# A change to a kernel

A Trainium2 kernel in Tile. Each change is traced through the code before it is run; then its result is given, and at the end why.

## The inputs

From the reference program:

~~~python
D_MODEL = 1024
BATCH = 1
SEQ = 1024
DEPTH = 1
N_META = 16
BLOCK = 128
PAD_FRONT = BLOCK - N_META
WINDOW = 128
A_HEADS = 4
A_QK_DIM = 64
A_V_DIM = 2 * A_QK_DIM
A_WIDTH = A_HEADS * A_V_DIM
B_HEADS = 8
B_KV_HEADS = 2
B_GROUP = B_HEADS // B_KV_HEADS
B_HEAD_DIM = 64
B_WIDTH = B_HEADS * B_HEAD_DIM
B_KV_WIDTH = B_KV_HEADS * B_HEAD_DIM
N_BUCKETS = 32
MAX_DISTANCE = 128
N_BIAS_HEADS = A_HEADS + B_HEADS
EPS = 1e-6
NEG = -1e30
COLS = [A_HEADS * 2 * A_QK_DIM, A_HEADS * 2 * A_QK_DIM, A_WIDTH, A_WIDTH,
        B_WIDTH, B_KV_WIDTH, B_KV_WIDTH, B_WIDTH, D_MODEL, D_MODEL]
SPLITS = [int(v) for v in np.cumsum(COLS)[:-1]]
D_IN = int(sum(COLS))
kernel_name = "hybrid_diffattn_swa_gated_encoder"
_drawn_inputs = setup_inputs
def setup_inputs(seed: int = 0) -> dict:
    key = jax.random.key(seed)
    ks = jax.random.split(key, 20)
    f32 = jnp.float32
    nrm = lambda k, shape, s: jax.random.normal(k, shape, f32) * s
    return {
        "x": nrm(ks[0], (BATCH, SEQ, D_MODEL), 1.0),
        "meta_tokens": nrm(ks[1], (N_META, D_MODEL), 1.0),
        "rel_bias": nrm(ks[2], (N_BUCKETS, N_BIAS_HEADS), 0.5),
        "pre_norm_g": 1.0 + nrm(ks[3], (DEPTH, D_MODEL), 0.01),
        "w_in": nrm(ks[4], (DEPTH, D_MODEL, D_IN), D_MODEL ** -0.5),
        "b_in": nrm(ks[5], (DEPTH, D_IN), 0.01),
        "lambda_q1": nrm(ks[6], (DEPTH, A_QK_DIM), 0.1),
        "lambda_k1": nrm(ks[7], (DEPTH, A_QK_DIM), 0.1),
        "lambda_q2": nrm(ks[8], (DEPTH, A_QK_DIM), 0.1),
        "lambda_k2": nrm(ks[9], (DEPTH, A_QK_DIM), 0.1),
        "subln_g": 1.0 + nrm(ks[10], (DEPTH, A_V_DIM), 0.01),
        "sink": nrm(ks[11], (DEPTH, B_HEADS), 0.5),
        "w_out_a": nrm(ks[12], (DEPTH, A_WIDTH, D_MODEL), A_WIDTH ** -0.5),
        "w_out_b": nrm(ks[13], (DEPTH, B_WIDTH, D_MODEL), B_WIDTH ** -0.5),
        "w_out": nrm(ks[14], (DEPTH, D_MODEL, D_MODEL), D_MODEL ** -0.5),
        "post_norm_g": 1.0 + nrm(ks[15], (DEPTH, D_MODEL), 0.01),
    }
def setup_inputs(seed=0):
    import zlib
    import numpy as np
    out = dict(_drawn_inputs(seed))
    spreads = {}
    factors = {'pre_norm_g': 3.955,
     'lambda_q1': 2.953,
     'lambda_k2': 8.0,
     'subln_g': 42.779,
     'sink': 64.0,
     'post_norm_g': 46.146,
     'b_in': 4.591}
    for name, (base, spread) in spreads.items():
        noise = np.random.default_rng([zlib.crc32(name.encode()), seed]).standard_normal(out[name].shape)
        drawn = base * np.exp(spread * noise) if base else spread * noise
        out[name] = __import__('jax').numpy.asarray(drawn.astype(out[name].dtype))
    for name, factor in factors.items():
        out[name] = (out[name] * factor).astype(out[name].dtype)
    return out
~~~

## The kernel

This version passes the check below.

~~~python
import math
from contextlib import ExitStack
from functools import partial
import numpy as np
import concourse.bass as bass
import concourse.tile as tile
from concourse import mybir
from concourse.masks import make_identity
F32 = mybir.dt.float32
F32R = mybir.dt.float32r
AF = mybir.ActivationFunctionType
ALU = mybir.AluOpType
AX = mybir.AxisListType
P = 128
D = 1024
KC = D // P
T = 1024
MT = 16
C = MT + T
SPLIT = MT + 512
NB = T // P
HA = 4
EPS = 1e-6
LAM_INIT = 0.2
NEG = -1e30
QA, KA, VA, ZA, QB, KB, VB, ZB, GA, GB = 0, 512, 1024, 1536, 2048, 2560, 2688, 2816, 3328, 4352
DIN = 5376
NBIN = DIN // P
LA = 2064
LB = 512
LT = LA + LB
UW = 1936
KCH = ((0, 264), (264, 264), (528, 512))
KCH4 = ((0, 264), (264, 264), (528, 256), (784, 256))
QCH = ((16, 512), (528, 512))
SCH = ((0, 348), (348, 346), (694, 346))
BIG = 3.0e38
AHEAD = 3
def _t5_bucket(rel):
    edges = (8, 12, 16, 23, 32, 46, 64, 91)
    n = abs(rel)
    if n < 8:
        b = n
    else:
        b = 7 + sum(n >= e for e in edges)
    return b + (16 if rel > 0 else 0)
def _onehot():
    m = np.zeros((33, LT), np.float32)
    for t in range(LA - 1):
        m[_t5_bucket(t - 1039), t] = 1.0
    for t in range(LB - 1):
        rel = t - 255
        if abs(rel) <= 128:
            m[_t5_bucket(rel), LA + t] = 1.0
        else:
            m[32, LA + t] = NEG
    return m
def build(tc, ins, out, dbg=None, stop=None):
    with ExitStack() as ctx:
        _body(ctx, tc, ins, out, dbg or {}, stop)
def _body(ctx, tc, A, out, dbg, stop):
    nc = tc.nc
    pe, act, dve, pool, sp = nc.tensor, nc.scalar, nc.vector, nc.gpsimd, nc.sync
    PS = bass.MemoryType.PSUM
    const = ctx.enter_context(tc.tile_pool(name="const", bufs=1))
    dram = ctx.enter_context(tc.tile_pool(name="dram", bufs=1, space=bass.MemoryType.DRAM))
    psmm = ctx.enter_context(tc.tile_pool(name="psmm", bufs=2, space=PS))
    hpool = ctx.enter_context(tc.tile_pool(name="hpool", bufs=1))
    wpool = ctx.enter_context(tc.tile_pool(name="wpool", bufs=2))
    ident = const.tile([P, P], F32, name="ident")
    make_identity(nc, ident)
    epst = const.tile([P, 1], F32, name="epst")
    pool.memset(epst, EPS)
    eps4 = const.tile([P, 1], F32, name="eps4")
    pool.memset(eps4, 4 * EPS)
    binT = const.tile([P, NBIN], F32, name="binT")
    neglam = const.tile([P, 1], F32, name="neglam")
    nsink = const.tile([P, 8], F32, name="nsink")
    gsub = const.tile([P, 1], F32, name="gsub")
    tab_d = dram.tile([12, LT], F32, name="tab_d")
    ta_d = [dram.tile([P, LA], F32, name=f"ta_d{h}") for h in range(HA)]
    tb_d = [dram.tile([2, P, LB], F32, name=f"tb_d{c}") for c in range(4)]
    ob_d = dram.tile([4, P, T], F32, name="ob_d")
    oa_d = dram.tile([4, P, T], F32, name="oa_d")
    zb_d = dram.tile([4, P, T], F32, name="zb_d")
    hn = [[hpool.tile([P, KC, SPLIT if t == 0 else T // 2], F32R, name=f"hn{p}{t}") for t in range(2)]
          for p in range(2)]
    def hslice(part, k, st, n):
        t = 0 if st < SPLIT else 1
        o = st - t * SPLIT
        return hn[part][t][:, k, o:o + n]
    def ld(o, i):
        return sp.dma_start(o, i)
    def load_w(src, kc=KC, into=None, whole=None):
        v = src.rearrange("(k p) c -> p k c", p=P)
        his, los = into or ([], [])
        if whole is not None:
            ld(whole, v)
        for k in range(0, kc, 2):
            if k % 4 == 0 and not into:
                his.append(wpool.tile([P, 4, P], F32R, tag="wh", name="wh", bufs=4))
                los.append(wpool.tile([P, 4, P], F32R, tag="wl", name="wl", bufs=4))
            o = slice(k % 4, k % 4 + 2)
            hi, lo = his[k // 4][:, o], los[k // 4][:, o]
            if whole is None:
                raw = wpool.tile([P, 2, P], F32, tag="wr", name="wr", bufs=3)
                ld(raw, v[:, k:k + 2])
            else:
                raw = whole[:, k:k + 2]
            pool.tensor_scalar(hi, raw, 1.0, 1.0, ALU.mult, ALU.mult)
            pool.tensor_tensor(lo, raw, hi, ALU.subtract)
        return his, los
    def proj(col, chunks, evac, w=None, room=lambda: psmm.tile([P, 512], F32, tag="mm", name="mm")):
        hi, lo = w or load_w(A["w_in"][0, :, col:col + P])
        for st, n in chunks:
            ps = room()
            i = 0
            for w, part in ((hi, 0), (hi, 1), (lo, 0)):
                for k in range(KC):
                    pe.matmul(ps[:, :n], lhsT=w[k // 4][:, k % 4, :], rhs=hslice(part, k, st, n),
                              start=(i == 0), stop=(i == 3 * KC - 1))
                    i += 1
                yield
            with tc.high_priority(100):
                evac(ps, st, n, binT[:, col // P:col // P + 1])
            yield
    def rstd(ss, st, n=P):
        act.activation(st[:n, 0:1], ss, AF.Sqrt, scale=4.0 / D, bias=eps4[:n])
        dve.tensor_scalar(st[:n, 3:4], ss, -4.0 / D, -4.0 * EPS, ALU.mult, ALU.add)
        dve.reciprocal(st[:n, 1:2], st[:n, 0:1])
        dve.scalar_tensor_tensor(st[:n, 4:5], st[:n, 1:2], st[:n, 3:4], st[:n, 1:2], ALU.mult, ALU.mult)
        dve.scalar_tensor_tensor(st[:n, 2:3], st[:n, 4:5], 3.0, st[:n, 1:2], ALU.add, ALU.mult)
        return st[:n, 2:3]
    def run(*gens):
        for g in gens:
            for _ in g:
                pass
    cA = ExitStack()
    sbp = cA.enter_context(tc.tile_pool(name="sbp", bufs=2, side="right", reuse_waits="tile"))
    psT = cA.enter_context(tc.tile_pool(name="psT", bufs=2, space=PS))
    psV = cA.enter_context(tc.tile_pool(name="psV", bufs=1, space=PS))
    psS = cA.enter_context(tc.tile_pool(name="psS", bufs=3, space=PS))
    def kt():
        return [sbp.tile([P, 2, C], F32R, tag="K", name="K", bufs=4) for _ in range(2)]
    def vt():
        return [sbp.tile([P, 9, P], F32R, tag="V", name="V", bufs=4) for _ in range(2)]
    def qt():
        return sbp.tile([P, 2, T], F32R, tag="Q", name="Q", bufs=2)
    KB_ = kt()
    VB_ = vt()
    xts = {}
    def load_x(b):
        xt = sbp.tile([P, D], F32, tag=("sb", "oT")[b % 5 > 2], name="xt", bufs=(3, 2)[b % 5 > 2])
        if b < 0:
            ld(xt[:MT], A["meta_tokens"])
        else:
            ld(xt, A["x"][0, b * P:(b + 1) * P, :])
        xts[b] = xt
    tc.keep_in_program_order(act.preload_act_table_set("sqrt_and_others"))
    order = [0, 1, -1, 2, 3, 4, 5, 6, 7]
    load_x(0)
    load_x(1)
    gb = sbp.tile([P, D], F32, tag="Q", name="gb", bufs=2)
    ld(gb, A["pre_norm_g"].partition_broadcast(P).rearrange("p o d -> p (o d)"))
    load_x(-1)
    bin_raw = sbp.tile([NBIN, P], F32, tag="am", name="bin_raw", bufs=1)
    pool.dma_start(bin_raw, A["b_in"].rearrange("o (c p) -> (o c) p", p=P))
    rb = const.tile([33, 12], F32, name="rb")
    rbs = const.tile([33, 2, 12], F32R, name="rbs")
    pool.memset(rb[32:33], 1.0)
    pool.dma_start(rb[:32], A["rel_bias"])
    oh = [sbp.tile([33, LT // 2], F32, tag="U", name="oh") for _ in range(2)]
    for j in range(2):
        pool.dma_start(oh[j], A["onehot"][:, j * (LT // 2):(j + 1) * (LT // 2)])
    pins = {}
    def pinned(eng, ins):
        if eng in pins:
            tc.add_manual_dep(ins.ins, pins[eng].ins.name, mybir.DependencyInfo(
                mybir.DependencyClass.NoSync, mybir.DependencyReason.DATA), reason="norm first")
    xss = {}
    def norm_block(b):
        n = MT if b < 0 else P
        xt = xts.pop(b)
        xs = sbp.tile([P, D], F32, tag=("ah", "al")[b % 2], name="xs")
        st = sbp.tile([P, 8], F32, tag="st", name="st", bufs=9)
        pins[act] = act.activation(xs[:n], xt[:n], AF.Square, accum_out=st[:n, 5:6])
        r = rstd(st[:n, 5:6], st, n)
        pins[dve] = dve.scalar_tensor_tensor(xs[:n], xt[:n], r, gb[:n], ALU.mult, ALU.mult)
        xss[b] = xs
    def turn_block(b):
        n = MT if b < 0 else P
        xs = xss.pop(b)
        t = 0 if b < 4 else 1
        o = 0 if b < 0 else (MT + b * P - t * SPLIT)
        for h in range(2):
            pt = (psT, psS)[h].tile([P, 4, P], F32, tag=("pT", "s")[h], name="pt")
            for k in range(4):
                kk = h * 4 + k
                pe.transpose(out=pt[:, k, :n], in_=xs[:n, kk * P:(kk + 1) * P], identity=ident[:n, :n])
            hi = hn[0][t][:, h * 4:h * 4 + 4, o:o + n]
            lo = hn[1][t][:, h * 4:h * 4 + 4, o:o + n]
            act.activation(hi, pt[:, :, :n], AF.Copy)
            dve.tensor_tensor(lo, pt[:, :, :n], hi, ALU.subtract)
    half = LT // 2
    hots = []
    def prepare():
        dve.tensor_copy(rbs[:, 0], rb)
        dve.tensor_tensor(rbs[:, 1], rb, rbs[:, 0], ALU.subtract)
        for j in range(2):
            hot = sbp.tile([33, half], F32R, tag="K", name="hot", bufs=4)
            pool.tensor_scalar(hot, oh[j], 1.0, 1.0, ALU.mult, ALU.mult)
            hots.append(hot)
    def tables():
        for j in range(2):
            hot = hots[j]
            tab = sbp.tile([12, half], F32, tag="U", name="tab")
            for s in range(0, half, 512):
                w = min(512, half - s)
                pb = psS.tile([P, 512], F32, tag="s", name="pb")
                for x in range(2):
                    pe.matmul(pb[:12, :w], lhsT=rbs[:, x], rhs=hot[:, s:s + w], start=(x == 0), stop=(x == 1))
                act.activation(tab[:, s:s + w], pb[:12, :w], AF.Copy, scale=8.0)
            act.dma_start(tab_d[:, j * half:(j + 1) * half], tab)
        b_copy(0)
        b_copy(1)
    def b_copy(c):
        r = tab_d[HA + 2 * c:HA + 2 * c + 2, LA:]
        act.dma_start(tb_d[c], bass.AP(r.tensor, r.offset, [[LT, 2], [0, P], [1, LB]]))
    def a_copy(h):
        r = tab_d[h, :LA]
        act.dma_start(ta_d[h], bass.AP(r.tensor, r.offset, [[0, P], [1, LA]]))
    onesm = const.tile([P, P], F32, name="onesm")
    pool.memset(onesm, 1.0 / P)
    def q_proj(col, Q, w=None):
        def evac(ps, st, n, b):
            o = st - MT
            act.activation(Q[:64, 0, o:o + n], ps[:64, :n], AF.Identity, bias=b[:64])
            act.activation(Q[64:, 1, o:o + n], ps[64:, :n], AF.Identity, bias=b[64:])
            dve.scalar_tensor_tensor(Q[64:, 0, o:o + n], ps[:64, :n], b[:64], Q[:64, 0, o:o + n],
                                     ALU.add, ALU.subtract)
            dve.scalar_tensor_tensor(Q[:64, 1, o:o + n], ps[64:, :n], b[64:], Q[64:, 1, o:o + n],
                                     ALU.add, ALU.subtract)
        yield from proj(col, QCH, evac, w)
    def k_proj(col, KH, KL, w=None):
        def evac(ps, st, n, b):
            for m in range(2):
                r = slice(64 * m, 64 * m + 64)
                hi = KH[r, m, st:st + n]
                x = act.activation(hi, ps[r, :n], AF.Identity, bias=b[r])
                y = dve.scalar_tensor_tensor(KL[r, m, st:st + n], ps[r, :n], b[r], hi, ALU.add, ALU.subtract)
                if w is not None:
                    pinned(act, x)
                    pinned(dve, y)
        yield from proj(col, KCH if w is None else KCH4, evac, w)
        for X in (KH, KL):
            Xf = X.bitcast(F32)
            act.dma_start(Xf[64:, 0], Xf[:64, 0])
            act.dma_start(Xf[:64, 1], Xf[64:, 1])
        yield
    def v_proj(col, put, w=None):
        vT = sbp.tile([P, C], F32, tag="oT", name="vT")
        def evac(ps, st, n, b):
            x = act.activation(vT[:, st:st + n], ps[:, :n], AF.Identity, bias=b)
            if w is not None:
                pinned(act, x)
        yield from proj(col, KCH if w is None else KCH4, evac, w)
        for b0, nb, rows in ((0, 4, P), (4, 4, P), (8, 1, MT)):
            pt = psT.tile([P, 4, P], F32, tag="pT", name="pT")
            for j in range(nb):
                o = 0 if b0 == 8 else MT + (b0 + j) * P
                pe.transpose(out=pt[:rows, j, :], in_=vT[:, o:o + rows], identity=ident)
            put(pt[:rows, :nb], b0, nb, rows)
            yield
    def put_a(VH, VL):
        def put(pt, b0, nb, rows):
            hi = VH[:rows, b0:b0 + nb]
            act.activation(hi, pt, AF.Copy)
            dve.tensor_tensor(VL[:rows, b0:b0 + nb], pt, hi, ALU.subtract)
        return put
    def put_b(VB):
        def put(pt, b0, nb, rows):
            for g in range(2):
                src = pt[:, :, 64 * g:64 * g + 64]
                hi = VB[g][:rows, b0:b0 + nb, :64]
                act.activation(hi, src, AF.Copy)
                dve.tensor_tensor(VB[g][:rows, b0:b0 + nb, 64:], src, hi, ALU.subtract)
        return put
    def take(gens, n):
        while n > 0 and gens:
            try:
                next(gens[0])
                n -= 1
            except StopIteration:
                gens.pop(0)
    def b_table(c):
        TB = sbp.tile([P, 2, 384], F32, tag="U", name="TB")
        ld(TB, bass.AP(tb_d[c].tensor, tb_d[c].offset + 127, [[LB - 1, P], [P * LB, 2], [1, 384]]))
        return TB
    def b_scores(c, i, Q, KH, KL, TB):
        g = c // 2
        k0, j0 = (0, 112) if i == 0 else (128 * i - 112, 0)
        W = min(384 - j0, C - k0)
        sb = sbp.tile([P, 2, 388], F32, tag="sb", name="sb", bufs=3)
        st = sbp.tile([P, 8], F32, tag="st", name="st", bufs=9)
        pool.tensor_copy(sb[:, :, 0], nsink[:, 2 * c:2 * c + 2])
        for j in range(2):
            s = psS.tile([P, 512], F32, tag="s", name="s")[:, :W]
            q = Q[:, j, i * P:(i + 1) * P]
            pe.matmul(s, lhsT=q, rhs=KH[:, g, k0:k0 + W], start=True, stop=False)
            pe.matmul(s, lhsT=q, rhs=KL[:, g, k0:k0 + W], start=False, stop=True)
            dve.tensor_tensor_reduce(out=sb[:, j, 1:W + 1], in0=s, in1=TB[:, j, j0:j0 + W], scale=-0.125,
                                     scalar=nsink[:, 2 * c + j:2 * c + j + 1], op0=ALU.add, op1=ALU.min,
                                     accum_out=st[:, j:j + 1])
            act.activation(sb[:, j, :W + 1], sb[:, j, :W + 1], AF.Exp, bias=st[:, j:j + 1], scale=-1.0,
                           accum_out=st[:, 2 + j:3 + j])
        dve.reciprocal(st[:, 4:6], st[:, 2:4])
        for j in range(2):
            pool.tensor_scalar(sb[:, j, 1:W + 1], sb[:, j, 1:W + 1], st[:, 4 + j:5 + j], 1.0, ALU.mult, ALU.mult)
        return sb
    def b_trans(i, sb):
        ah = sbp.tile([P, 4, 256], F32R, tag="ah", name="ah")
        al = sbp.tile([P, 4, 256], F32R, tag="al", name="al")
        if i == 0:
            blocks = ((17, P, 0), (17 + P, P, 1), (1, MT, 8))
        else:
            blocks = tuple((1 + P * j, P, i - 1 + j) for j in range(3 if i < NB - 1 else 2))
        for x in range(0, len(blocks), 2):
            pt = psT.tile([P, 2, 256], F32, tag="pT", name="pT")
            sub = blocks[x:x + 2]
            for y, (o, rows, _) in enumerate(sub):
                for j in range(2):
                    pe.transpose(out=pt[:rows, y, j * P:(j + 1) * P], in_=sb[:, j, o:o + rows], identity=ident)
            rows, n = sub[0][1], len(sub)
            act.activation(ah[:rows, x:x + n], pt[:rows, :n], AF.Copy)
            dve.tensor_tensor(al[:rows, x:x + n], pt[:rows, :n], ah[:rows, x:x + n], ALU.subtract)
        return ah, al, blocks
    def b_values(i, ah, al, blocks, VB, ob):
        pv = psV.tile([P, 512], F32, tag="pv", name="pv")
        n, last = 0, 2 * len(blocks) - 1
        for a in (ah, al):
            for x, (_, rows, blk) in enumerate(blocks):
                pe.matmul(pv[:, :256], lhsT=VB[:rows, blk, :], rhs=a[:rows, x, :], start=(n == 0), stop=(n == last))
                n += 1
        t = sbp.tile([P, 256], F32, tag="sq", name="bt", bufs=1)[:64]
        act.activation(t, pv[64:, :256], AF.Copy)
        for j in range(2):
            dve.tensor_tensor(ob[64 * j:64 * j + 64, i * P:(i + 1) * P], pv[:64, j * P:(j + 1) * P],
                              t[:, j * P:(j + 1) * P], ALU.add)
    def wtiles(tag):
        parts = [sbp.tile([P, KC, P], F32R, tag="V", name=tag, bufs=4) for _ in range(2)]
        return [[x[:, 4 * j:4 * j + 4] for j in range(2)] for x in parts]
    def whole():
        return sbp.tile([P, KC, P], F32, tag="K", name="wraw", bufs=4)
    W3 = [load_w(A["w_in"][0, :, KB:KB + P], whole=whole())]
    load_x(2)
    W3.append(load_w(A["w_in"][0, :, VB:VB + P], whole=whole()))
    load_x(3)
    Q = qt()
    first = []
    for j, b in enumerate(order):
        with tc.high_priority(150):
            for x in order[:AHEAD] if j == 0 else order[j + AHEAD - 1:j + AHEAD]:
                norm_block(x)
            turn_block(b)
        if j == 0:
            pb = psV.tile([P, 512], F32, tag="pv", name="pb")
            pe.transpose(out=pb[:, :NBIN], in_=bin_raw, identity=ident[:NBIN, :NBIN])
            dve.tensor_copy(binT, pb[:, :NBIN])
        if j + 5 < len(order):
            load_x(order[j + 5])
        if j == 2:
            first = [k_proj(KB, *KB_, w=W3[0]), v_proj(VB, put_b(VB_), w=W3[1])]
        if j == 6:
            lam4 = sbp.tile([P, 4, 64], F32, tag="r0", name="lam4", bufs=1)
            for m, n in enumerate(("lambda_q1", "lambda_k1", "lambda_q2", "lambda_k2")):
                ld(lam4[:, m], A[n].partition_broadcast(P).rearrange("p o d -> p (o d)"))
            ld(nsink, A["sink"].partition_broadcast(P).rearrange("p o d -> p (o d)"))
            ld(gsub, A["subln_g"].rearrange("o p -> p o"))
            dve.tensor_scalar(nsink, nsink, -1.0, None, ALU.mult)
            dve.tensor_scalar(gsub, gsub, -0.5 * (1.0 - LAM_INIT), None, ALU.mult)
            lj = sbp.tile([P, 64], F32, tag="sq", name="lj", bufs=1)
            ls = const.tile([P, 2], F32, name="ls")
            for m in range(2):
                dve.tensor_tensor(lj, lam4[:, 2 * m], lam4[:, 2 * m + 1], ALU.mult)
                dve.tensor_reduce(ls[:, m:m + 1], lj, AX.X, ALU.add)
        if j == 2:
            prepare()
        if j == 4:
            tables()
        if b == -1:
            W3.append(load_w(A["w_in"][0, :, QB:QB + P], into=wtiles("wq")))
            first.append(q_proj(QB, Q, W3[2]))
        if b == -1 or b > 1 and b % 2:
            for x, g in enumerate(first):
                if x < 2 or b in (3, 7):
                    for _ in range(4):
                        next(g)
    tc.keep_in_program_order(act.preload_act_table_set("natural_log_exp_and_others"))
    tc.keep_in_program_order(act.activation(ls, ls, AF.Exp))
    dve.tensor_tensor(neglam, ls[:, 1:2], ls[:, 0:1], ALU.subtract)
    dve.tensor_scalar(neglam, neglam, -LAM_INIT, None, ALU.add)
    TB = b_table(0)
    run(*first)
    KA_, VA_, QA_ = kt(), vt(), None
    late = []
    def flush(n=0):
        while len(late) > n:
            late.pop(0)()
    def b_step(i, sb, VB, ob, c):
        x = b_trans(i, sb)
        def values():
            b_values(i, *x, VB, ob)
            if i == NB - 1:
                act.dma_start(ob_d[c], ob)
        late.append(values)
    prev = None
    if True:
        for c in range(4):
            fill = []
            if c < 3:
                Qn = qt()
                TBn = b_table(c + 1)
                fill.append(q_proj(QB + P * (c + 1), Qn))
            else:
                QA_ = qt()
                fill.append(q_proj(QA, QA_))
            if c == 0:
                fill.append(v_proj(VA, put_a(*VA_)))
            if c == 2:
                fill.append(k_proj(KA, *KA_))
            steps = {0: 24, 1: 8, 2: 21, 3: 8}[c]
            ob = sbp.tile([P, T], F32, tag="oT", name="ob")
            if c < 2:
                b_copy(c + 2)
            else:
                a_copy(c - 2)
            for i in range(NB):
                cur = b_scores(c, i, Q, *KB_, TB)
                take(fill, (steps + NB - 1) // NB // 2)
                flush(1)
                if prev is not None:
                    prev()
                prev = partial(b_step, i, cur, VB_[c // 2], ob, c)
                take(fill, (steps + NB - 1) // NB - (steps + NB - 1) // NB // 2)
            run(*fill)
            if c < 3:
                Q, TB = Qn, TBn
    if stop == "B":
        cA.close()
        return
    def a_table(h):
        U = sbp.tile([P, UW], F32, tag="U", name="U")
        ld(U, bass.AP(ta_d[h].tensor, ta_d[h].offset + 127, [[LA - 1, P], [1, UW]]))
        return U
    def a_scores(i, Q, KH, KL, U, fill):
        st = sbp.tile([P, 8], F32, tag="st", name="st", bufs=9)
        sbs = []
        for m in range(2):
            q = Q[:, m, i * P:(i + 1) * P]
            sb = sbp.tile([P, C], F32, tag="sb", name="sb", bufs=3)
            u0 = 896 - P * i
            lim = BIG
            for o, n in SCH:
                s = psS.tile([P, 512], F32, tag="s", name="s")[:, :n]
                pe.matmul(s, lhsT=q, rhs=KH[:, m, o:o + n], start=True, stop=False)
                pe.matmul(s, lhsT=q, rhs=KL[:, m, o:o + n], start=False, stop=True)
                dve.tensor_tensor_reduce(out=sb[:, o:o + n], in0=s, in1=U[:, u0 + o:u0 + o + n], scale=-0.125,
                                         scalar=lim, op0=ALU.add, op1=ALU.min, accum_out=st[:, m:m + 1])
                lim = st[:, m:m + 1]
            act.activation(sb, sb, AF.Exp, bias=st[:, m:m + 1], scale=-1.0, accum_out=st[:, 2 + m:3 + m])
            if m == 0:
                take(fill, 1)
            sbs.append(sb)
        dve.reciprocal(st[:, 4:6], st[:, 2:4])
        dve.tensor_tensor(st[:, 6:7], st[:, 5:6], neglam, ALU.mult)
        pool.tensor_scalar(sbs[1], sbs[1], st[:, 6:7], 1.0, ALU.mult, ALU.mult)
        dve.scalar_tensor_tensor(sbs[0], sbs[0], st[:, 4:5], sbs[1], ALU.mult, ALU.add)
        return sbs[0]
    def a_trans(i, sb, box):
        if i % 2 == 0:
            box[:] = [sbp.tile([P, 4, 256], F32R, tag=t, name=t) for t in ("ah", "ah", "al", "al")]
            box.append(sbp.tile([MT, 2, 256], F32R, tag="am", name="am", bufs=1))
        h0, h1, l0, l1, am = box
        r = slice((i % 2) * P, (i % 2) * P + P)
        pt = psT.tile([P, 512], F32, tag="pT", name="pT")
        pe.transpose(out=pt[:MT, :P], in_=sb[:, :MT], identity=ident)
        act.activation(am[:, 0, r], pt[:MT, :P], AF.Copy)
        dve.tensor_tensor(am[:, 1, r], pt[:MT, :P], am[:, 0, r], ALU.subtract)
        for x, (hi, lo) in enumerate(((h0, l0), (h1, l1))):
            pt = psT.tile([P, 4, P], F32, tag="pT", name="pT")
            for j in range(4):
                o = MT + (4 * x + j) * P
                pe.transpose(out=pt[:, j], in_=sb[:, o:o + P], identity=ident)
            act.activation(hi[:, :, r], pt, AF.Copy)
            dve.tensor_tensor(lo[:, :, r], pt, hi[:, :, r], ALU.subtract)
        return box
    def a_values(i, box, VH, VL, oT):
        h0, h1, l0, l1, am = box
        pv = psV.tile([P, 512], F32, tag="pv", name="pv")
        o = pv[:, :256]
        n = 0
        for V, tiles, m in ((VH, (h0, h1), 0), (VL, (h0, h1), 0), (VH, (l0, l1), 1)):
            for blk in range(9):
                if blk < 8:
                    lhsT, rhs = V[:, blk, :], tiles[blk // 4][:, blk % 4, :]
                else:
                    lhsT, rhs = V[:MT, 8, :], am[:, m, :]
                pe.matmul(o, lhsT=lhsT, rhs=rhs, start=(n == 0), stop=(n == 26))
                n += 1
        oc = oT[:, (i - 1) * P:(i + 1) * P]
        sq = sbp.tile([P, 256], F32, tag="sq", name="sq", bufs=1)
        r0 = sbp.tile([P, 256], F32, tag="r0", name="r0", bufs=1)
        act.activation(oc, o, AF.Copy)
        act.activation(sq, o, AF.Square)
        return pv, oc, sq, r0
    def a_norm(pv, oc, sq, r0):
        ms = pv[:, 256:]
        pe.matmul(ms, lhsT=onesm, rhs=sq, start=True, stop=True)
        act.activation(r0, ms, AF.Ln, bias=epst)
        act.activation(r0, r0, AF.Exp, scale=-0.5)
        tt = sq
        dve.scalar_tensor_tensor(tt, ms, EPS, r0, ALU.add, ALU.mult)
        dve.tensor_tensor(tt, tt, r0, ALU.mult)
        dve.scalar_tensor_tensor(tt, tt, 3.0, r0, ALU.subtract, ALU.mult)
        dve.scalar_tensor_tensor(oc, oc, gsub, tt, ALU.mult, ALU.mult)
    def z_proj(j):
        z = sbp.tile([P, T], F32, tag="U", name="z")
        def evac(ps, st, n, b):
            act.activation(z[:, st - MT:st - MT + n], ps[:, :n], AF.Identity, bias=b)
        yield from proj(ZB + P * j, QCH, evac)
        act.dma_start(zb_d[j], z)
        yield
    box = []
    def a_step(h, i, sb, V, oT):
        a_trans(i, sb, box)
        if i % 2:
            b_ = list(box)
            def values():
                x = a_values(i, b_, *V, oT)
                def norm():
                    a_norm(*x)
                    if i == NB - 1:
                        act.dma_start(oa_d[h], oT)
                late.append(norm)
            late.append(values)
    U = a_table(0)
    K, V, Q = KA_, VA_, QA_
    if True:
        for h in range(HA):
            fill = []
            if h < HA - 1:
                Kn, Vn, Qn, Un = kt(), vt(), qt(), a_table(h + 1)
                if h + 2 < HA:
                    a_copy(h + 2)
                o = P * (h + 1)
                fill = [v_proj(VA + o, put_a(*Vn)), k_proj(KA + o, *Kn), q_proj(QA + o, Qn)]
            else:
                fill = [z_proj(j) for j in range(4)]
            oT = sbp.tile([P, T], F32, tag="oT", name="oT")
            for i in range(NB):
                cur = a_scores(i, Q, *K, U, fill)
                take(fill, 1)
                if late:
                    late.pop(0)()
                if prev is not None:
                    prev()
                prev = partial(a_step, h, i, cur, V, oT)
                take(fill, 3)
            if h == HA - 1:
                prev()
                flush()
            run(*fill)
            if h < HA - 1:
                K, V, Q, U = Kn, Vn, Qn, Un
    cA.close()
    if stop == "A":
        return
    SEVEN = (
        ("P1", (("p1", "P1"),)),
        ("P2", (("c11", "p1", "P2"),)),
        ("P6", (("u2", "p1", "P6"),)),
        ("P5", (("u4", "u2", "P5"),)),
        ("P3", (("c12", "u4", "P3"),)),
        ("P7", (("u3", "u2", "P7"), ("c22", "u3", "P5"))),
        ("P4", (("c21", "u3", "P4"),)))
    FIRST = (
        ("P1", (("p1", "P1"),)),
        ("P2", (("c11", "p1", "P2"),)),
        ("P3", ()),
        ("P6", (("u2", "p1", "P6"),)),
        ("P5", (("u4", "u2", "P5"), ("c12", "u4", "P3"))),
        ("P7", (("u3", "u2", "P7"), ("c22", "u3", "P5"))),
        ("P4", (("c21", "u3", "P4"),)))
    LAST = (
        ("P4", ()),
        ("P6", (("p6", "P6"),)),
        ("P5", (("u4", "p6", "P5"),)),
        ("P7", (("u3", "p6", "P7"), ("u5", "u3", "P5"), ("u6", "u3", "P4"))),
        ("P1", (("p1", "P1"), ("c22", "u5", "P1"), ("c21", "u6", "P1"), ("u7", "u4", "P1"))),
        ("P3", (("c12", "u7", "P3"),)),
        ("P2", (("c11", "p1", "P2"),)))
    H = T // 2
    mixp = ctx.enter_context(tc.tile_pool(name="mixp", bufs=1, reuse_waits="tile"))
    TB = mixp.tile([P, KC + 1, T], F32, name="TB")
    turn = [0]
    def tl():
        turn[0] += 1
        return TB[:, turn[0] % (KC + 1)]
    ga_d = dram.tile([4, P, T], F32, name="ga_d")
    gb_d = dram.tile([4, P, T], F32, name="gb_d")
    sg_d = dram.tile([KC, P, T], F32, name="sg_d")
    first = [True]
    def sigmoid(o, i, b=0.0):
        if first[0]:
            tc.keep_in_program_order(act.preload_act_table_set("sigmoid_and_others"))
        x = act.activation(o, i, AF.Sigmoid, bias=b)
        if first[0]:
            tc.keep_in_program_order(x)
            first[0] = False
    tp = ctx.enter_context(tc.tile_pool(name="tp", bufs=1, reuse_waits="tile"))
    psP = ctx.enter_context(tc.tile_pool(name="psP", bufs=6, reuse_waits="tile", space=PS))
    cG = ExitStack()
    gp = cG.enter_context(tc.tile_pool(name="gp", bufs=1, side="right", reuse_waits="tile"))
    def product():
        return psP.tile([P, H], F32, tag="pp", name="pp")
    t1, t2, t4 = [[tp.tile([P, 4, H], F32R, tag=f"t{n}{p}", name=f"t{n}{p}") for p in range(2)] for n in (1, 2, 4)]
    b11 = [hn[p][0][:, 0:4, MT:] for p in range(2)]
    b21 = [hn[p][0][:, 4:8, MT:] for p in range(2)]
    b12 = t3 = [hn[p][1][:, 0:4] for p in range(2)]
    b22 = [hn[p][1][:, 4:8] for p in range(2)]
    add, sub = ALU.add, ALU.subtract
    def split(t, x, k=slice(None), lo_eng=pool):
        act.activation(t[0][:, k], x, AF.Copy)
        lo_eng.tensor_tensor(t[1][:, k], x, t[0][:, k], sub)
    def combos():
        def halves(f):
            for j in range(2):
                k = slice(2 * j, 2 * j + 2)
                x = tl().rearrange("p (k t) -> p k t", k=2)
                f(x, k, j)
                yield
                xs[j] = x
        xs = [None, None]
        def f1(x, k, j):
            dve.tensor_tensor(x, b12[0][:, k], b11[0][:, k], sub)
            dve.tensor_tensor(x, x, b12[1][:, k], add)
            dve.tensor_tensor(x, x, b11[1][:, k], sub)
            split(t1, x, k)
        def f2(x, k, j):
            dve.tensor_tensor(x, b22[0][:, k], xs[j], sub)
            dve.tensor_tensor(x, x, b22[1][:, k], add)
            split(t2, x, k)
        def f4(x, k, j):
            dve.tensor_tensor(x, b21[0][:, k], xs[j], sub)
            dve.tensor_tensor(x, x, b21[1][:, k], add)
            split(t4, x, k)
        def f3(x, k, j):
            dve.tensor_tensor(x, b22[0][:, k], b12[0][:, k], sub)
            dve.tensor_tensor(x, x, b22[1][:, k], add)
            dve.tensor_tensor(x, x, b12[1][:, k], sub)
        for f in (f1, f2, f4, f3):
            yield from halves(f)
        for j in range(2):
            split(t3, xs[j], slice(2 * j, 2 * j + 2))
        yield
    def seven(steps, a, b, room, wroom, result, tmp=None, between={}, cut=None):
        val = dict(P1=a["a11"], P2=a["a12"], P4=a["a22"])
        def total(n, x, y, op):
            val[n] = wroom.tile([P, 4, P], F32, tag="ws", name="ws", bufs=3)
            dve.tensor_tensor(val[n], x, y, op)
        def operand(n):
            if n in ("P5", "P6", "P3") and "P5" not in val:
                total("P5", a["a21"], a["a22"], add)
            if n in ("P6", "P3") and "P6" not in val:
                total("P6", val["P5"], a["a11"], sub)
            if n == "P3":
                total(n, a["a12"], val["P6"], sub)
            if n == "P7":
                total(n, a["a11"], a["a21"], sub)
            hi = wpool.tile([P, 4, P], F32R, tag="wh", name="wh", bufs=4)
            lo = wpool.tile([P, 4, P], F32R, tag="wl", name="wl", bufs=4)
            split((hi, lo), val[n])
            return hi, lo
        x = {}
        for n, ops in steps:
            run(between.get(n, ()))
            hi, lo = operand(n)
            for cs in (slice(0, H),) if n != cut else (slice(0, H // 2), slice(H // 2, H)):
                x[n] = product()
                i = 0
                for w, part in ((hi, 0), (hi, 1), (lo, 0)):
                    for k in range(4):
                        pe.matmul(x[n][:, cs], lhsT=w[:, k], rhs=b[n][part][:, k, cs], start=(i == 0), stop=(i == 11))
                        i += 1
                for o, *src in ops:
                    if cs.start == 0:
                        x[o] = (tmp and tmp(o)) or room.tile([P, H], F32, tag="c", name="c", bufs=4 if tmp else 6)
                    src = [x[y][:, cs] for y in src]
                    if len(src) == 1:
                        act.activation(x[o][:, cs], src[0], AF.Copy)
                    else:
                        dve.tensor_tensor(x[o][:, cs], *src, add)
                    if o[0] == "c":
                        result(o, x[o][:, cs], cs)
            yield
    IN = dict(P1=b11, P2=b21, P3=b22, P4=t4, P5=t1, P6=t2, P7=t3)
    def gate_a(j, o, g):
        def evac(h, v, b):
            t = slice(h * H, h * H + H)
            sg = gp.tile([P, H], F32, tag="c", name="c", bufs=6)
            sigmoid(sg, v, b)
            dve.scalar_tensor_tensor(sg, v, b, sg, ALU.add, ALU.mult)
            dve.tensor_tensor(g[:, t], sg, o[:, t], ALU.mult)
            if h:
                act.dma_start(ga_d[j], g)
        return evac
    def gate_b(j):
        z, o, s = tl(), tl(), tl()
        ld(z, zb_d[j])
        ld(o, ob_d[j])
        sigmoid(s, z)
        dve.tensor_tensor(z, z, s, ALU.mult)
        dve.tensor_tensor(z, z, o, ALU.mult)
        act.dma_start(gb_d[j], z)
    pieces = combos()
    for j in range(4):
        o, g = tl(), tl()
        ld(o, oa_d[j])
        ev = gate_a(j, o, g)
        def evac(ps, st, n, b):
            if st == QCH[0][0]:
                next(pieces)
                next(pieces)
            ev((st - MT) // H, ps, b)
        run(proj(ZA + P * j, QCH, evac, **({"room": product} if j else {})))
    def gates(col, m, to, done=None, steps=SEVEN, between={}):
        col += P * m
        v = A["w_in"][0, :, col:col + 2 * P].rearrange("(j k p) c -> j p k c", p=P, j=2)
        a = {}
        for j in range(2):
            r = gp.tile([P, 4, 2 * P], F32, tag="wr4", name="wr4", bufs=3)
            ld(r, v[j])
            for i in range(2):
                a[f"a{i + 1}{j + 1}"] = r[:, :, i * P:i * P + P]
        count = [0, 0]
        def result(o, v, _):
            c, h = int(o[1]) - 1, int(o[2]) - 1
            sigmoid(to[c][:, h * H:h * H + H], v, binT[:, col // P + c:col // P + c + 1])
            count[c] += 1
            if done and count[c] == 2:
                done(c)
        run(seven(steps, a, IN, gp, gp, result, between=between))
    for p in range(4):
        s = [tl(), tl()]
        gates(GA, 2 * p, s, lambda c: act.dma_start(sg_d[2 * p + c], s[c]), between={} if p else {"P6": pieces})
        gate_b(p)
    for p in range(4):
        gates(GB, 2 * p, [TB[:, 2 * p + c] for c in range(2)], steps=LAST if p == 3 else SEVEN)
    cG.close()
    room = [tp.tile([P, 2, T], F32, tag=f"t4{p}", name="room") for p in range(2)]
    room = [room[j // 2][:, j % 2] for j in range(4)]
    GBs = [[t[p] for t in (t2, t1)] for p in range(2)]
    GAs = [hpool.tile([P, 4, T], F32R, tag=f"hn{p}0", name=f"ga{p}") for p in range(2)]
    GAs = [[x[:, :, h * H:h * H + H] for h in range(2)] for x in GAs]
    def gated(src, G):
        for j in range(4):
            ld(room[j], src[j])
        for h in range(2):
            for j in range(4):
                split([G[p][h] for p in range(2)], room[j][:, h * H:h * H + H], j, dve)
    def mix(br, m):
        (hi,), (lo,) = load_w(A[("w_out_b", "w_out_a")[br]][0, :, m * P:(m + 1) * P], 4)
        gh, gl = (GBs, GAs)[br]
        if br:
            ld(room[m % 4], sg_d[m])
        for h in range(2):
            t = slice(h * H, h * H + H)
            py = product()
            i = 0
            for w, g in ((hi, gh), (hi, gl), (lo, gh)):
                for k in range(4):
                    pe.matmul(py, lhsT=w[:, k, :], rhs=g[h][:, k], start=(i == 0), stop=(i == 11))
                    i += 1
            acc = TB[:, m, t]
            if br == 0:
                dve.tensor_tensor(acc, py, acc, ALU.mult)
            else:
                sg = room[m % 4][:, t]
                dve.tensor_tensor(sg, py, sg, ALU.mult)
                dve.tensor_tensor(acc, acc, sg, add)
    gated(gb_d, GBs)
    gated(ga_d, GAs)
    wsp = ctx.enter_context(tc.tile_pool(name="wsp", bufs=1, side="right", reuse_waits="tile"))
    rp = ExitStack()
    rw = rp.enter_context(tc.tile_pool(name="rw", bufs=1, side="right", reuse_waits="tile"))
    W = {}
    for j, i in ((0, 0), (0, 1), (1, 1), (1, 0)):
        W[j, i] = rw.tile([P, 4, H], F32, name=f"w{j}{i}")
        ld(W[j, i], A["w_out"][0, j * H:j * H + H, i * H:i * H + H].rearrange("(k p) c -> p k c", p=P))
    w11, w12, w21, w22 = W[0, 0], W[0, 1], W[1, 0], W[1, 1]
    k2 = [slice(0, 2), slice(2, 4)]
    def both(f, *x):
        for k in k2:
            f(*(y[:, k] for y in x))
    def tt(op):
        return lambda o, a, b: dve.tensor_tensor(o, a, b, op)
    def sp2(t, x, e=dve):
        for k in k2:
            split(t, x[:, k], k, e)
    o11, o21, o22, o2 = b12, b22, t2, t1
    work = [lambda: sp2(o11, w11), lambda: both(tt(sub), w11, w12, w11), lambda: both(tt(sub), w12, w22, w12),
            lambda: sp2(o21, w21)]
    for m in range(KC):
        mix(0, m)
        if m % 2:
            work.pop(0)()
    work = [lambda: sp2(o22, w22), lambda: both(tt(sub), w22, w22, w11), lambda: both(tt(sub), w21, w21, w22),
            lambda: sp2(o2, w22)]
    for m in range(KC):
        mix(1, m)
        if m % 2:
            work.pop(0)()
    o13 = [hpool.tile([P, KC, H], F32R, tag=f"hn{p}0", name=f"o13{p}") for p in range(2)]
    o1, o3 = [[x[:, 4 * i:4 * i + 4] for x in o13] for i in range(2)]
    t4 = [tp.tile([P, 4, H], F32R, tag=f"t4{p}", name=f"t4{p}") for p in range(2)]
    sp2(o1, w11)
    sp2(o3, w12)
    sp2(t4, w21)
    rp.close()
    OUT = dict(P1=o11, P2=o21, P3=o22, P4=t4, P5=o1, P6=o2, P7=o3)
    with tc.tile_pool(name="fp", bufs=2, side="right", reuse_waits="tile") as fp:
        pg = TB[:, KC]
        ld(pg, A["post_norm_g"].partition_broadcast(P).rearrange("p o d -> p (o d)"))
        sqrt = [True]
        def out_pair(p):
            a = {f"a{i + 1}{j + 1}": TB[:, 4 * j:4 * j + 4, (2 * p + i) * P:(2 * p + i + 1) * P] for i in range(2) for j in range(2)}
            st, y, x, n, rest = {}, {}, {}, [0, 0], []
            def block(i):
                if i not in y:
                    st[i] = fp.tile([P, 9], F32, tag="fs", name="fs", bufs=4)
                    y[i] = fp.tile([P, D], F32, tag="fy", name="fy", bufs=3)
                return y[i]
            def tmp(o):
                if o[0] == "c":
                    return block(int(o[1]) - 1)[:, H * (int(o[2]) - 1):H * int(o[2])]
            def result(o, v, cs):
                i, t = int(o[1]) - 1, int(o[2]) - 1
                b = 2 * p + i
                yb, s = block(i), st[i]
                c = slice(t * H + cs.start, t * H + cs.stop)
                junk = fp.tile([P, H], F32, tag="junk", name="junk", bufs=1)
                act.activation(junk[:, cs], v, AF.Square, accum_out=s[:, 6 + n[i]:7 + n[i]])
                last = p == 3 and i == 1
                (pool if last else dve).tensor_tensor(yb[:, c], v, pg[:, c], ALU.mult)
                n[i] += 1
                if n[i] == 2:
                    x[i] = fp.tile([P, D], F32, tag="fx", name="fx")
                    ld(x[i], A["x"][0, b * P:(b + 1) * P, :])
                    dve.tensor_tensor(s[:, 5:6], s[:, 6:7], s[:, 7:8], add)
                if last and n[i] in (1, 3):
                    rest.pop(0)()
                if n[i] < 2 + last:
                    return
                if last:
                    dve.tensor_tensor(s[:, 5:6], s[:, 5:6], s[:, 8:9], add)
                if sqrt[0]:
                    tc.keep_in_program_order(act.preload_act_table_set("sqrt_and_others"))
                    sqrt[0] = False
                r = rstd(s[:, 5:6], s)
                def half(t):
                    c = slice(t * H, t * H + H)
                    dve.scalar_tensor_tensor(yb[:, c], yb[:, c], r, x[i][:, c], ALU.mult, add)
                    if p == 3:
                        act.dma_start(out[0, b * P:(b + 1) * P, c], yb[:, c])
                    elif t == 0:
                        act.dma_start(out[0, b * P:(b + 1) * P, :], yb)
                for t in (1, 0):
                    if p == 3 and i == 0:
                        rest.append(partial(half, t))
                    else:
                        half(t)
            return seven(SEVEN if p else FIRST, a, OUT, fp, wsp, result, tmp, cut="P4" if p == 3 else None)
        for p in range(4):
            run(out_pair(p))
_INS = ['x', 'meta_tokens', 'rel_bias', 'pre_norm_g', 'w_in', 'b_in', 'lambda_q1', 'lambda_k1', 'lambda_q2',
        'lambda_k2', 'subln_g', 'sink', 'w_out_a', 'w_out_b', 'w_out', 'post_norm_g']
_OUTS = [((1, T, D), 'float32')]
def kernel(**inputs):
    import concourse.bacc as _bacc
    from concourse.bass_utils import run_bass_kernel_spmd as _run
    nc = _bacc.Bacc("TRN2", target_bir_lowering=False, num_devices=1)
    arrays, aps = {}, {}
    data = {n: np.ascontiguousarray(inputs[n]) for n in _INS}
    data["onehot"] = _onehot()
    for n, a in data.items():
        arrays[f"in_{n}_dram"] = a
        aps[n] = nc.dram_tensor(f"in_{n}_dram", a.shape, mybir.dt.from_np(a.dtype), kind="ExternalInput").ap()
    shape, dtype = _OUTS[0]
    out = nc.dram_tensor("out_0_dram", shape, mybir.dt.from_np(np.dtype(dtype)), kind="ExternalOutput").ap()
    with tile.TileContext(nc) as tc:
        build(tc, aps, out)
    r = _run(nc, [arrays], core_ids=[0])
    return r.results[0]["out_0_dram"]
~~~

## The check

Each version is built for the chip and then run in the instruction-level simulator with its race detector on. The run must end, and the outputs must be finite and agree with the reference within bounds. A version can fail by a data race, a semaphore race, a deadlock, NaN or inf, wrong values, a read of memory that it has not written, or a refusal by the build. The simulator fills memory that was never written with NaN and refuses most reads of bytes that still belong to an earlier tile. Tile gives a tile its slot at its first write; tiles of one tag take their slots in the order in which the code first writes them, while other ready work may be reordered; a deadlock over slots is found when the kernel is built. The race detector takes semaphore waits and drains, with what follows from them, as order. Queue order serves between TensorE's matmuls and transposes, except in the row-tile case below; on another engine it does not order a compute instruction's write after an earlier compute instruction's read, whatever the distance. It also counts as data races, when nothing orders them, two engines on one PSUM bank and 32-partition quadrant, reads included; two matmuls from different row tiles of one tiling mode into one bank and quadrant; and two Pool instructions in which different Q7 cores both read or both write the same 16 partitions, the cores being counted from each operand's start partition. A wait on an engine's compute instruction covers its earlier compute instructions. Most reads of SBUF or PSUM bytes last written under another tensor's name are refused, padding included.

## Change 1, to the kernel above

~~~diff
--- before.py
+++ after.py
@@ -163,7 +163,7 @@
     gb = sbp.tile([P, D], F32, tag="Q", name="gb", bufs=2)
     ld(gb, A["pre_norm_g"].partition_broadcast(P).rearrange("p o d -> p (o d)"))
     load_x(-1)
-    bin_raw = sbp.tile([NBIN, P], F32, tag="am", name="bin_raw", bufs=1)
+    bin_raw = sbp.tile([NBIN, P], F32, tag="r0", name="bin_raw", bufs=1)
     pool.dma_start(bin_raw, A["b_in"].rearrange("o (c p) -> (o c) p", p=P))
     rb = const.tile([33, 12], F32, name="rb")
     rbs = const.tile([33, 2, 12], F32R, name="rbs")
@@ -231,6 +231,12 @@
         act.dma_start(ta_d[h], bass.AP(r.tensor, r.offset, [[0, P], [1, LA]]))
     onesm = const.tile([P, P], F32, name="onesm")
     pool.memset(onesm, 1.0 / P)
+    zero = sbp.tile([80, 256], F32, tag="sq", name="zero", bufs=1)
+    pool.memset(zero, 0.0)
+    vm = [sbp.tile([80, P], F32R, tag=f"vm{j}", name=f"vm{j}", bufs=1) for j in range(2)]
+    am = sbp.tile([80, 256], F32R, tag="am", name="am", bufs=1)
+    for x in (*vm, am):
+        pool.tensor_scalar(x, zero[:, :x.shape[1]], 1.0, 1.0, ALU.mult, ALU.mult)
     def q_proj(col, Q, w=None):
         def evac(ps, st, n, b):
             o = st - MT
@@ -271,8 +277,14 @@
                 pe.transpose(out=pt[:rows, j, :], in_=vT[:, o:o + rows], identity=ident)
             put(pt[:rows, :nb], b0, nb, rows)
             yield
-    def put_a(VH, VL):
+    def put_a(VH, VL, VM):
         def put(pt, b0, nb, rows):
+            if b0 == 8:
+                src = pt[:, 0]
+                act.activation(VM[:MT], src, AF.Copy)
+                act.activation(VM[64:80], src, AF.Copy)
+                dve.tensor_tensor(VM[32:48], src, VM[:MT], ALU.subtract)
+                return
             hi = VH[:rows, b0:b0 + nb]
             act.activation(hi, pt, AF.Copy)
             dve.tensor_tensor(VL[:rows, b0:b0 + nb], pt, hi, ALU.subtract)
@@ -401,7 +413,7 @@
     dve.tensor_scalar(neglam, neglam, -LAM_INIT, None, ALU.add)
     TB = b_table(0)
     run(*first)
-    KA_, VA_, QA_ = kt(), vt(), None
+    KA_, VA_, QA_ = kt(), vt() + [vm[0]], None
     late = []
     def flush(n=0):
         while len(late) > n:
@@ -479,13 +491,13 @@
     def a_trans(i, sb, box):
         if i % 2 == 0:
             box[:] = [sbp.tile([P, 4, 256], F32R, tag=t, name=t) for t in ("ah", "ah", "al", "al")]
-            box.append(sbp.tile([MT, 2, 256], F32R, tag="am", name="am", bufs=1))
-        h0, h1, l0, l1, am = box
+        h0, h1, l0, l1 = box
         r = slice((i % 2) * P, (i % 2) * P + P)
         pt = psT.tile([P, 512], F32, tag="pT", name="pT")
         pe.transpose(out=pt[:MT, :P], in_=sb[:, :MT], identity=ident)
-        act.activation(am[:, 0, r], pt[:MT, :P], AF.Copy)
-        dve.tensor_tensor(am[:, 1, r], pt[:MT, :P], am[:, 0, r], ALU.subtract)
+        act.activation(am[:MT, r], pt[:MT, :P], AF.Copy)
+        act.activation(am[32:48, r], pt[:MT, :P], AF.Copy)
+        dve.tensor_tensor(am[64:80, r], pt[:MT, :P], am[:MT, r], ALU.subtract)
         for x, (hi, lo) in enumerate(((h0, l0), (h1, l1))):
             pt = psT.tile([P, 4, P], F32, tag="pT", name="pT")
             for j in range(4):
@@ -494,19 +506,16 @@
             act.activation(hi[:, :, r], pt, AF.Copy)
             dve.tensor_tensor(lo[:, :, r], pt, hi[:, :, r], ALU.subtract)
         return box
-    def a_values(i, box, VH, VL, oT):
-        h0, h1, l0, l1, am = box
+    def a_values(i, box, VH, VL, VM, oT):
+        h0, h1, l0, l1 = box
         pv = psV.tile([P, 512], F32, tag="pv", name="pv")
         o = pv[:, :256]
         n = 0
-        for V, tiles, m in ((VH, (h0, h1), 0), (VL, (h0, h1), 0), (VH, (l0, l1), 1)):
-            for blk in range(9):
-                if blk < 8:
-                    lhsT, rhs = V[:, blk, :], tiles[blk // 4][:, blk % 4, :]
-                else:
-                    lhsT, rhs = V[:MT, 8, :], am[:, m, :]
-                pe.matmul(o, lhsT=lhsT, rhs=rhs, start=(n == 0), stop=(n == 26))
+        for V, tiles in ((VH, (h0, h1)), (VL, (h0, h1)), (VH, (l0, l1))):
+            for blk in range(8):
+                pe.matmul(o, lhsT=V[:, blk, :], rhs=tiles[blk // 4][:, blk % 4, :], start=(n == 0), stop=False)
                 n += 1
+        pe.matmul(o, lhsT=VM, rhs=am, start=False, stop=True)
         oc = oT[:, (i - 1) * P:(i + 1) * P]
         sq = sbp.tile([P, 256], F32, tag="sq", name="sq", bufs=1)
         r0 = sbp.tile([P, 256], F32, tag="r0", name="r0", bufs=1)
@@ -549,7 +558,7 @@
         for h in range(HA):
             fill = []
             if h < HA - 1:
-                Kn, Vn, Qn, Un = kt(), vt(), qt(), a_table(h + 1)
+                Kn, Vn, Qn, Un = kt(), vt() + [vm[(h + 1) % 2]], qt(), a_table(h + 1)
                 if h + 2 < HA:
                     a_copy(h + 2)
                 o = P * (h + 1)
~~~

### Trace

1. The hunks in order:
 - `bin_raw` [42,128] moves from tag "am" to tag "r0".
 - New tiles: `zero` [80,256] on "sq", `vm[0]` and `vm[1]` [80,128] F32R on "vm0" and "vm1", and one lasting `am` [80,256] F32R on "am". All three F32R tiles are filled with zero by Pool.
 - `put_a` takes `VM`. For `b0 == 8` it writes VM rows 0-15, 64-79 and 32-47 and returns.
 - `KA_, VA_` becomes a three-item V list with `vm[0]`.
 - `a_trans` drops the per-pair "am" tile and writes rows 0-15, 32-47 and 64-79 of the lasting `am`.
 - `a_values` runs 24 matmuls plus one of K=80.
 - The head loop passes `vm[(h + 1) % 2]`.

2. Tag "r0", bufs 1. The writers in code order are `bin_raw` (DMA), `lam4` at j == 6, then `r0` in `a_norm`. `bin_raw` is last read by `pe.transpose(out=pb[:, :NBIN], in_=bin_raw...)` at j == 0, well ahead of `lam4`. Its row is 512 bytes, against 1024 for the others, so the slot does not grow. Closed.

3. Tag "sq", bufs 1. `zero` is written by the memset, before `lj` at j == 6 and before every `bt` and `sq`. Its readers are the three `pool.tensor_scalar` lines just below. Those wait only on the memset and on new slots, so `lj` cannot be held for ever. `zero` is 1024 bytes a row, as is `sq`.

4. Space: "am" was [16,2,256], 2048 bytes; it is now 1024. "vm0" and "vm1" add 512 each. The net change is zero bytes.

5. Legality of the fills: Pool reads `zero` F32 and writes F32R in SBUF, all from partition 0. The slice `zero[:, :x.shape[1]]` is [80,128] for `vm` and [80,256] for `am`. The neighbouring Pool instructions start at the same partition, so core k serves the same 16 partitions in each of them. Tile still places the memset-to-copy dependency.

6. Operands in `put_a`: `put(pt[:rows, :nb], ...)` with rows 16 and nb 1 gives [16,1,128], and `pt[:, 0]` is [16,128]. The ScalarE copies read PSUM partitions 0-15 and write SBUF rows 0-15 and 64-79. VectorE takes one PSUM input and one SBUF input and writes rows 32-47. The Trainium skill's VectorE page describes a hang for two SBUF tensor inputs starting in different quadrants; here only one input is in SBUF, so that form does not arise. The same holds for `am[64:80, r]`, whose inputs are PSUM and `am[:MT, r]`. The starts 0, 32 and 64 are quadrant starts, and each access lies within one quadrant.

7. Are all 80 rows written before the K=80 matmul? Rows 16-31 and 48-63 keep the Pool zeros for good, since no later line touches them. Rows 0-15, 32-47 and 64-79 get data. For `vm[0]`, `v_proj(VA, put_a(*VA_))` in B's c == 0 writes them; for `vm[1]`, head 0's fill does. In `am`, both 128-column halves are written by the even and odd trips of `a_trans`. No NaN is left in the contraction.

8. Arithmetic: VM holds hi, lo, hi at rows 0, 32, 64; `am` holds hi, hi, lo. The sum is Vhi·ahi + Vlo·ahi + Vhi·alo, exactly the three removed blk == 8 matmuls. `VH[:, 8]` and `VL[:, 8]` go unwritten for A, but `blk in range(8)` no longer reads them. `put_b` keeps its own block 8.

9. The accumulation group: n == 0 carries `start`, the other 23 carry neither flag, and the K=80 matmul carries `stop=True`. They share one output region in `pv`, 128 partitions by 256 columns. K=80 starts at partition 0 and spans three row quadrants, so it needs the full-height row tile, like the 128-row matmuls. TensorE order inside the bank therefore serves.

10. Is `am` overwritten before its reader is issued? It is one lasting tile, so code order decides the values. Within an iteration, `late.pop(0)()` comes before `prev()`. B's last iteration leaves two entries: `flush(1)` leaves one and `prev()` adds one. Head 0:
 - i = 0 pops one, and B's last `b_step` adds one (two left).
 - i = 1 pops one, and `a_step(0)` writes columns 0-127.
 - i = 2 pops the last, then `a_step(1)` writes columns 128-255 and appends values(1).
 - i = 3 pops values(1), which reads `am`; it appends the norm, and only then does `a_step(2)` write `am`.
 - i = 4 pops that norm, and `a_step(3)` appends.

 The pattern repeats every two trips, and step 7's values are popped at i = 1 of the next head, before that head's `a_step(0)`. On the last head, `prev()` issues `a_step(7)` and `flush()` issues values(7); values(5) was popped at i = 7 before `a_step(6)`. Each read precedes the next overwrite, and Tile puts ScalarE's and VectorE's overwrite behind the TensorE read.

11. Is `vm[h % 2]` overwritten while head h still needs it? Head h+1's fill starts with `v_proj` for h+2, which writes `vm[(h+2) % 2]`, the same tile. Its generator gives 4 yields for each of 3 KCH chunks, 12 in all, then three for the puts; the b0 == 8 put is the 15th `next`. Each i takes 1 in `a_scores`, 1, and then 3, so 5. The 15th falls in the last `take` of i = 2. Values(h, 7) is appended at i = 0 of head h+1 and popped at i = 1. Thus the last read comes one iteration before the overwrite. For head 3 the fill is `z_proj`, with no `vm` write.

12. Can the single buffers form a waiting cycle? The `vm` overwrite at i = 2 waits on matmuls issued at i = 1, whose inputs were all issued earlier. The `am` overwrite waits on values popped earlier in the same iteration. Neither wait points forward in the code, and neither tile needs a second slot.

13. Calls: `put_a(*Vn)` passes three items, `a_values(i, b_, *V, oT)` matches `VH, VL, VM, oT`, and `list(box)` has four items for `h0, h1, l0, l1 = box`. `wtiles` and `VB_` still use plain `vt()`-sized lists.

14. Weighing: no step led to a failure. The riskiest new access is the single lasting `vm` tile rewritten two heads on. It is closed by the 15th-yield count at i = 2 against `late.pop(0)()` at i = 1. The `am` reuse is closed by the pop standing before `prev()`. What remains open is small: an unseen builder objection to the K=80 operand or to the partition-shifted writes. The forecast is that the version passes.

Verdict before the run: it passes the check (chance of passing: 91 in 100).

### Result

The version passed the check.

## Why change 1 passed

A near version was refused by the build:

~~~text
ValueError: Not enough space for pool "sbp" with 120.71875 kb per partition, max_allocated=0 in MemoryType.SB. There was 119.3125 kb per partition left
  Pool allocated at kernel.py:139
  line 910, in kernel: build(tc, aps, out)
  line 59, in build: with ExitStack() as ctx:
~~~

From that version to this one:

~~~diff
--- before.py
+++ after.py
@@ -164,5 +164,5 @@
     ld(gb, A["pre_norm_g"].partition_broadcast(P).rearrange("p o d -> p (o d)"))
     load_x(-1)
-    bin_raw = sbp.tile([NBIN, P], F32, tag="am", name="bin_raw", bufs=1)
+    bin_raw = sbp.tile([NBIN, P], F32, tag="r0", name="bin_raw", bufs=1)
     pool.dma_start(bin_raw, A["b_in"].rearrange("o (c p) -> (o c) p", p=P))
     rb = const.tile([33, 12], F32, name="rb")
@@ -232,8 +232,8 @@
     onesm = const.tile([P, P], F32, name="onesm")
     pool.memset(onesm, 1.0 / P)
-    zero = const.tile([80, 256], F32, name="zero")
+    zero = sbp.tile([80, 256], F32, tag="sq", name="zero", bufs=1)
     pool.memset(zero, 0.0)
-    vm = [const.tile([80, P], F32R, name=f"vm{j}") for j in range(2)]
-    am = const.tile([80, 256], F32R, name="am")
+    vm = [sbp.tile([80, P], F32R, tag=f"vm{j}", name=f"vm{j}", bufs=1) for j in range(2)]
+    am = sbp.tile([80, 256], F32R, tag="am", name="am", bufs=1)
     for x in (*vm, am):
         pool.tensor_scalar(x, zero[:, :x.shape[1]], 1.0, 1.0, ALU.mult, ALU.mult)
~~~

The place most easily broken is space in SBUF, which the near version's message reports: pool "sbp" needed 120.71875 kb and 119.3125 kb was left, 1.40625 kb short. There `zero`, `vm` and `am` stood in `const`: 1024 + 2·512 + 1024 = 3072 bytes per partition taken from what `sbp` could get. Meanwhile tag "am" held only `bin_raw`, 512 bytes, in place of the old 2048.

In this version the three kinds of tile sit in `sbp`. `zero` rides on tag "sq" and `bin_raw` on "r0", slots already 1024 bytes wide, so neither adds bytes. `am` (1024) and the two `vm` tiles (512 each) take the 2048 bytes that the old [16,2,256] tile had. By the message's figures, `sbp` rises by 1536 bytes to 122.21875 kb and `const` returns 3 kb, leaving 122.3125 kb: 96 bytes to spare. These two totals are derived, not printed. The rule, that tiles of one tag share slots of the largest size, comes from Tile; the limit comes from the message.

The values hold because `late.pop(0)()` issues the reader of `am` before `prev()` overwrites it, and a `vm` tile is rewritten at i = 2 after its last reader at i = 1. Rows between the three strips keep the Pool zeros.

On a chip. No chip run of this version is shown, and a pass in the simulator leaves that open.

The trace in hindsight. The forecast was right. Step 4 decided the space: 2048 bytes out, 1024 + 512 + 512 in, recounted as zero growth. It formed no total, so the 96-byte margin went unseen, and step 14 named `vm` reuse rather than space as the riskiest access. Steps 10 and 11 recount correctly: values(1) is popped at i = 3 before `a_step(2)`, and the fifteenth `next` falls in the last `take` of i = 2. Step 9's full-height row tile for K=80 was asserted without a cited rule; the pass shows the checker accepts the operand and its bank order. The pass also settles, for the checker, the builder doubts left open in step 14.

To carry over. When scratch tiles are added beside a nearly full pool, count per partition which pool and tag each lands in: a tile under an existing tag costs only what exceeds that tag's largest tile, times the tag's `bufs`, while a separately named `const` tile with `bufs=1` costs its full row.
